# A change to a kernel

A Trainium2 kernel in raw Bass for eight cores. Each change is traced through the code before it is run; then its result is given, and at the end why.

## The inputs

From the reference program:

~~~python
D_MODEL = 2048
BATCH = 1
SEQ = 8192
DEPTH = 2
MEM_LEN = 256
HEAD_DIM = 128
N_MIX_HEADS = D_MODEL // HEAD_DIM
MEM_HEADS = 4
MEM_W = MEM_HEADS * HEAD_DIM
ATTN_GROUPS = ((128, 1), (512, 4), (2048, 16))
ATTN_HEADS = N_MIX_HEADS - MEM_HEADS
HEADS_PER_GROUP = ATTN_HEADS // len(ATTN_GROUPS)
ATTN_W = ATTN_HEADS * HEAD_DIM
ATTN_OUT_W = HEADS_PER_GROUP * HEAD_DIM
BLK = 128
SGU_GROUPS = ATTN_HEADS
SGU_GROUP_DIM = HEAD_DIM
SGU_W = SGU_GROUPS * SGU_GROUP_DIM
SGU_CHUNK = 128
ROT_DIM = HEAD_DIM // 4
ROPE_THETA = 500000.0
FFN_HIDDEN = ((8 * D_MODEL // 3 + 255) // 256) * 256
NORM_EPS = 1e-6
LN_EPS = 1e-5
NEG_INF = -1e30
kernel_name = 'hybrid_dilated_attn_gmlp_memory_trunk'
def setup_inputs(seed: int = 0) -> dict:
    key = jax.random.key(seed)
    ks = jax.random.split(key, 24)
    n_a = (DEPTH + 1) // 2
    n_b = DEPTH // 2
    def dense(k, shape, fan_in):
        return jax.random.normal(k, shape, jnp.float32) * (fan_in ** -0.5)
    def gain(k, shape):
        return 1.0 + 0.02 * jax.random.normal(k, shape, jnp.float32)
    def small(k, shape):
        return 0.02 * jax.random.normal(k, shape, jnp.float32)
    x = jax.random.normal(ks[0], (BATCH, SEQ, D_MODEL), jnp.float32)
    mem = jax.random.normal(ks[1], (BATCH, MEM_LEN, D_MODEL), jnp.float32)
    offset = jax.random.randint(ks[2], (BATCH, 1), 0, 4096, dtype=jnp.int32)
    positions = offset + jnp.arange(SEQ, dtype=jnp.int32)[None, :]
    return {
        'x': x,
        'mem': mem,
        'positions': positions,
        'mix_norm': gain(ks[3], (DEPTH, D_MODEL)),
        'mem_norm': gain(ks[4], (DEPTH, D_MODEL)),
        'w_mem_kv': dense(ks[5], (DEPTH, D_MODEL, 2 * MEM_W), D_MODEL),
        'ffn_norm': gain(ks[6], (DEPTH, D_MODEL)),
        'w_gate': dense(ks[7], (DEPTH, D_MODEL, FFN_HIDDEN), D_MODEL),
        'w_up': dense(ks[8], (DEPTH, D_MODEL, FFN_HIDDEN), D_MODEL),
        'w_down': dense(ks[9], (DEPTH, FFN_HIDDEN, D_MODEL), FFN_HIDDEN),
        'attn_w_in': dense(ks[10], (n_a, D_MODEL, 3 * ATTN_W + MEM_W), D_MODEL),
        'attn_w_out': dense(ks[11], (n_a, ATTN_OUT_W + MEM_W, D_MODEL), ATTN_OUT_W + MEM_W),
        'sgu_w_in': dense(ks[12], (n_b, D_MODEL, 2 * SGU_W + MEM_W), D_MODEL),
        'sgu_ln_g': gain(ks[13], (n_b, SGU_W)),
        'sgu_ln_b': small(ks[14], (n_b, SGU_W)),
        'sgu_w_spatial': dense(ks[15], (n_b, SGU_GROUPS, SGU_CHUNK, SGU_CHUNK), SGU_CHUNK),
        'sgu_b_spatial': gain(ks[16], (n_b, SGU_GROUPS, SGU_CHUNK)),
        'sgu_w_out': dense(ks[17], (n_b, SGU_W + MEM_W, D_MODEL), SGU_W + MEM_W),
        'final_norm': gain(ks[18], (D_MODEL,)),
    }
~~~

## The kernel

This version passes the check below. Parts that the changes do not touch are left out, as marked.

~~~python
import heapq
import numpy as np
import concourse.bass as bass
import concourse.mybir as mybir
from contextlib import ExitStack
from concourse.bass_utils import run_bass_kernel_spmd
F32 = mybir.dt.float32
BF16 = mybir.dt.bfloat16
F16 = mybir.dt.float16
I32 = mybir.dt.int32
AF = mybir.ActivationFunctionType
ALU = mybir.AluOpType
# ... lines 13 to 23 left out
class Op:
    __slots__ = ("eng", "ins", "wr", "dur", "deps", "raw", "prio", "slot", "cnt", "pos", "start",
                 "end", "cons", "after", "follow", "nd", "lat", "tbl", "waits", "sig", "clk", "ready")
class Prog:
# ... lines 28 to 43 left out
    def op(self, eng, ins, rd=(), wr=(), dur=0.3, slot=None, lat=0.12, tbl=None, prio=None, after=()):
# ... lines 45 to 80 left out
        o.after = list(after)
        o.follow = []
        assert all(a.eng == eng for a in o.after)
# ... lines 84 to 87 left out
    def schedule(self):
        for o in self.ops:
            o.nd = len(o.deps) + len(o.after)
            o.ready = 0.0
            for d in o.after:
# ... lines 93 to 159 left out
    def sync(self):
        know = {e: {} for e in ENGS}
        for o in self.glob:
# ... lines 163 to 178 left out
            for key, (val, d) in need.items():
                implied = False
                for key2, (val2, d2) in need.items():
                    if key2 != key and d2.clk.get(key, 0) >= val:
# ... lines 183 to 252 left out
    def r(self, lo=0, hi=None):
        hi = self.n if hi is None else hi
        return ("S", self.off + lo * self.es, self.off + hi * self.es)
# ... lines 256 to 277 left out
def build():
# ... lines 279 to 285 left out
    posr = din("posr", [128, 1024], I32)
# ... lines 287 to 323 left out
    tki = sb("tki", 130 * KB, 2 * KB, I32)
# ... lines 325 to 409 left out
    def spdma(f, rd, wr, slot, mb, **kw):
        return P.op("sp", f, rd, wr, mb / 0.33, slot=slot, **kw)
# ... lines 412 to 443 left out
    def interleave(a, b):
        na, nb = len(a), len(b)
        j = 0
        for i, f in enumerate(a):
            f()
            while j < nb and (j + 1) * na <= (i + 1) * nb:
                b[j]()
                j += 1
        while j < nb:
            b[j]()
            j += 1
# ... lines 455 to 458 left out
    spdma(lambda q: q.dma_start(out=gT.ap, in_=gT_d), [], [gT.r()], "c1", 0.1)
    spdma(lambda q: q.dma_start(out=invf, in_=invf_d), [], [kreg("invf")], "c3", 0.1)
    spdma(lambda q: q.dma_start(out=tki.ap, in_=posr[:, 0:512]), [], [tki.r()], "c5", 0.25)
    spdma(lambda q: q.dma_start(out=validb, in_=valid_d), [], [kreg("valid")], "c2", 0.1)
    spdma(lambda q: q.dma_start(out=lngb, in_=lngb_d), [], [kreg("lngb")], "c4", 0.1)
# ... lines 464 to 467 left out
    def angles():
        dve(lambda v: v.tensor_scalar(out=tang.ap, in0=tki.ap, scalar1=invf[:, 0:1], scalar2=None, op0=ALU.mult),
            [tki.r(), kreg("invf")], [tang.r()], 512)
        dve(lambda v: v.tensor_scalar(out=tcm.ap, in0=tang.ap, scalar1=float(np.pi / 2), scalar2=None, op0=ALU.add),
            [tang.r()], [tcm.r()], 512)
        for a in (tang, tcm):
            dve(lambda v, a=a: v.tensor_scalar(out=tki.ap, in0=a.ap, scalar1=float(1.0 / TWO_PI), scalar2=None, op0=ALU.mult),
                [a.r()], [tki.r()], 512)
            dve(lambda v: v.tensor_copy(out=tkf.ap, in_=tki.ap), [tki.r()], [tkf.r()], 512)
            for c_ in (C1, C2):
                dve(lambda v, a=a, c_=c_: v.scalar_tensor_tensor(out=a.ap, in0=tkf.ap, scalar=-c_, in1=a.ap, op0=ALU.mult, op1=ALU.add),
                    [tkf.r(), a.r()], [a.r()], 512)
            dve(lambda v, a=a: v.tensor_scalar(out=a.ap, in0=a.ap, scalar1=3.14159, scalar2=-3.14159, op0=ALU.min, op1=ALU.max),
                [a.r()], [a.r()], 512)
    def sines(bi):
        n, q, dst = XB[bi][2], QUAD[bi][0], tabs[bi]
        qs = slice(32 * q, 32 * q + 32)
        for lo, src, sc, rg in ((0, tcm, 1.0, []), (n, tang, invf[qs, 1:2], [kreg("invf")])):
            for j in range(4):
                act(lambda a, j=j, lo=lo, src=src, sc=sc: a.activation(out=dst.ap[32 * j:32 * j + 32, lo:lo + n], in_=src.ap[qs, 0:n], func=AF.Sin, scale=sc),
                    [src.r()] + rg, [dst.r(lo, lo + n)], n, tbl="sin")
# ... lines 489 to 492 left out
    def rotary(b, bi, parts):
        i = rot_i[0] % 2
        rot_i[0] += 1
        n, tab = XB[bi][2], tabs[bi]
# ... lines 497 to 532 left out
    def norm_T(src_of, n, g0, keep_rs=None, own=None):
# ... lines 534 to 547 left out
        def front(after=()):
            dmas = []
            for qd in range(4):
                dst = quarter(qd)
                dmas.append(pooldma(lambda g, dst=dst, qd=qd: g.dma_start(out=dst, in_=src_of(qd)), [],
                                    qreg(qd), f"x{sid}_{qd}", 4 * n * 512 / 1e6, after=after))
# ... lines 554 to 572 left out
    def x_src(bi):
        n = XB[bi][2]
        return lambda qd: xT[:, XOFF[bi] + qd * 4 * n: XOFF[bi] + (qd + 1) * 4 * n]
# ... lines 576 to 600 left out
    def halo_in(bi):
        n = XB[bi][2]
# ... lines 603 to 605 left out
        src = x_src(bi)
# ... lines 607 to 609 left out
        c0, nt = TILE0[bi], n // 128
# ... lines 611 to 615 left out
        def prep(qd):
            lo, hi = qd * 4 * n, (qd + 1) * 4 * n
            tmp = sqt[qd % 2 if bi in (1, 2, 3) else 0]
# ... lines 619 to 632 left out
    def halo_units(bi, hb):
        kind, _, n = XB[bi]
# ... lines 635 to 641 left out
        def v_out(b, tt):
            tile = TILE0[bi] + tt
# ... lines 644 to 662 left out
        def kunit(u):
            def f():
# ... lines 665 to 671 left out
                def tile(hd):
                    lo = hd * HALO + TILE0[bi] * 128
                    return KTh[lo:lo + n], [KTh.r(lo, lo + n)]
                if u == 0:
                    put.append(rotary(b, bi, 128))
# ... lines 677 to 683 left out
        return ([v_quarters] if bi < 2 else [vunit(t) for t in range(n // 128)]), [kunit(u) for u in range(4)]
# ... lines 685 to 693 left out
    def own_v(gi):
        units = []
        def unit(j):
            def f():
                ws = [weights(("v", gi, h), w0[W0_V[gi][h]]) for h in range(2)]
                b = nextbank(P0B)
                for hf in range(2):
                    pe([(lambda t, k=k, hf=hf: t.matmul(
                        bank(b), own_tile(hT[k * TOK:(k + 1) * TOK], gi, j), ws[hf][(k % 8) * 512:(k % 8 + 1) * 512],
                        start=(hf == 0 and k == 0), stop=(hf == 1 and k == 15))) for k in range(hf * 8, hf * 8 + 8)],
                       [ws[hf].r(), hT.r(hf * 8 * TOK, (hf + 1) * 8 * TOK)], [PB(b)], 512)
                lo = (gi * 8 + j) * 512
                act(lambda a: a.copy(out=Vo[lo:lo + 512], in_=bank(b)), [PB(b)], [Vo.r(lo, lo + 512)], 512)
            return f
        return [unit(j) for j in range(8)]
# ... lines 709 to 734 left out
        qk = QK[s % 2]
        units = []
        put = {}
        def unit(x, u, th):
            def f():
                pc, c = divmod(x * 3 + u, 2)
                w = weights(("qk", s, pc), w0[W0_S + s * 3 + pc])
                b = nextbank(OB)
                proj(b, 512, [(lambda t, k=k: t.matmul(
                    bank(b), w[k * 256 + c * 128:k * 256 + c * 128 + 128], hT[k * TOK + th * 512:k * TOK + th * 512 + 512],
                    start=(k == 0), stop=(k == 15))) for k in range(16)], [w.r()] + hT.r3(16, TOK, th * 512, th * 512 + 512))
                def tile(i):
                    row = x * 3 + i
                    lo = row * TOK
                    st = (1, 4, 8)[row // 2] if row % 2 else 16
                    m = 512 // st
                    dst = qk[lo:lo + TOK].rearrange("p (r m) -> p r m", r=st)[:, :, th * m:(th + 1) * m] if st > 1 else qk[lo + th * 512:lo + th * 512 + 512]
                    return dst, qk.r3(st, 2 * m, lo + th * m, lo + (th + 1) * m), st
                def copy(i, src, to):
                    dst, rg, st = tile(i)
                    copy_rows(b, 512, src, dst, rg, to, st)
                if u == 0:
                    put[x, th] = rotary(b, 6 + th, 96)
                    copy(2, 3, 1)
                    return
                copy(u - 1, None, 0)
                copy(2, 0, u + 1)
                put[x, th](u - 1, *tile(u - 1))
                if u == 2:
                    put[x, th](2, *tile(2))
            return f
        for x in range(2):
            for u in range(3):
                for th in range(2):
                    units.append(unit(x, u, th))
        return units
    def qm_units():
        def unit(m, th):
            def f():
                w = weights(("qm", m // 2), w0[W0_QM[m // 2]])
                c = m % 2
                b = nextbank(OB)
                proj(b, 512, [(lambda t, k=k: t.matmul(
                    bank(b), w[k * 256 + c * 128:k * 256 + c * 128 + 128], hT[k * TOK + th * 512:k * TOK + th * 512 + 512],
                    start=(k == 0), stop=(k == 15))) for k in range(16)], [w.r()] + hT.r3(16, TOK, th * 512, th * 512 + 512))
                lo = m * TOK + th * 512
                act(lambda a: a.copy(out=qmT[lo:lo + 512], in_=bank(b)), [PB(b)], [qmT.r(lo, lo + 512)], 512)
            return f
        return [unit(m, th) for m in range(4) for th in range(2)]
    OB = (0, 1)
    def xnorm(bi):
        kind, th, n = XB[bi]
        return norm_T(x_src(bi), n, 0, own=th if kind == "own" else None)
    H = [halo_in(bi) for bi in range(6)]
    def run(fs):
        for f in fs:
            f()
    parts = []
    for h in range(2):
        rb, ld = R.load(w0[W0_V[2][h]], at=PLAN["v", 2][h], parts=2)
        held["v", 2, h] = (rb, R.gen[rb.off // KB])
        parts += ld
    for qd in range(4):
        parts[qd]()
        H[0][1](qd)
    for h in range(2):
        weights(("k", 2, h), w0[W0_K[2][h]])
    WB = 7
    warm = [P.op("pe", lambda t: t.matmul(bank(WB), ones, wsrc.ap, start=True, stop=True), [ON_R, wsrc.r()], [], 0.43, prio=1e9)
            for _ in range(40)]
    angles()
    sines(0)
    run(H[0][2])
    for bi in (1, 2, 3):
        sines(bi)
    dve(lambda v: v.tensor_copy(out=vbf_h[:, 0:21], in_=validb), [kreg("valid")], [kreg("vbf")], 21)
    def loads(bi):
        return [H[bi][1](qd) for qd in range(4)]
    loads(1)
    v_, k_ = halo_units(0, H[0][0])
# ... lines 815 to 840 stand in the diff
    run(v_ + k_)
    nm = norm_T(lambda qd: memT_d[:, qd * 1024:(qd + 1) * 1024], 256, 64, keep_rs=rsm)
    nm[0]()
    mraw = nm[2]
    def mem1(k):
        sl = slice(k * 256, (k + 1) * 256)
        dve(lambda v: v.scalar_tensor_tensor(out=memT1p[sl], in0=mraw[sl], scalar=gT[80 + k:81 + k], in1=rsm.ap, op0=ALU.mult, op1=ALU.mult),
            [mraw.r(sl.start, sl.stop), rsm.r(), gT.r()], [memT1p.r(sl.start, sl.stop)], 256)
        nm[1][k]()
    v_, k_ = halo_units(5, H[5][0])
    ov = own_v(0)
    qk0 = qk_units(0)
    mu = mem_units(0, nm[2], memKTs[0], memVs[0])
    qm = qm_units()
    run(v_ + ov[0:4] + k_ + ov[4:8])
    interleave(qk0[0:8], [lambda k=k: mem1(k) for k in range(16)])
    spdma(lambda q: q.dma_start(out=m1x, in_=memT1p.ap), [memT1p.r()], [kreg("m1x")], "m1", 0.52)
    run(mu[0:4] + qk0[8:12] + qm[0:4] + mu[4:6] + qm[4:8])
    pt_i = [0]
    su_i = [0]
    mem_last = [None]
    pm_i = [0]
    ma_i = [0]
    def mem_attn(layer, m, q_ap, q_reg, dst, dst_regs):
        memKT, memV, pt = memKTs[layer], memVs[layer], pts[layer]
        if layer:
            scb, (accb, denb) = (4, 5), (6, 7)
            rv, rr = rdm.ap, rdm.r()
            shp = lambda a: a.rearrange("p (a t) -> p a t", t=128)
        else:
            scb, (accb, denb) = (2, 3), ((4, 5), (6, 7))[ma_i[0] % 2]
            ro = (ma_i[0] % 2) * 512
            rv, rr = rden0[ro:ro + 512], rden0.r(ro, ro + 512)
            shp = lambda a: a
        ma_i[0] += 1
        pp = []
        for mt in range(2):
            sb_ = nextbank(scb)
            p = pt[pt_i[0] % len(pt)]
            pt_i[0] += 1
            pp.append(p)
            pe([lambda t, sb_=sb_, mt=mt: t.matmul(bank(sb_), memKT[m * 256 + mt * 128:m * 256 + mt * 128 + 128], q_ap, start=True, stop=True)],
               [memKT.r(m * 256, m * 256 + 256)] + q_reg, [PB(sb_)], 512)
            act(lambda a, sb_=sb_, p=p: a.activation(out=p.ap, in_=bank(sb_), func=AF.Exp, scale=128 ** -0.5), [PB(sb_)], [p.r()], 512, tbl="exp")
        for mt in range(2):
            pe([lambda t, mt=mt: t.matmul(bank(accb), memV[mt * 512 + m * 128:mt * 512 + m * 128 + 128], pp[mt].ap, start=(mt == 0), stop=(mt == 1)),
                lambda t, mt=mt: t.matmul(bank(denb), ones, pp[mt].ap, start=(mt == 0), stop=(mt == 1))],
               [memV.r(), pp[mt].r(), ON_R], [PB(accb), PB(denb)], 512)
        act(lambda a: a.activation(out=rv, in_=bank(denb), func=AF.Ln), [PB(denb)], [rr], 512, tbl="exp")
        mem_last[0] = act(lambda a: a.activation(out=rv, in_=rv, func=AF.Exp, scale=-1.0), [rr], [rr], 512, tbl="exp")
        i0 = shp(bank(accb))
        i1 = shp(rv)
        dve(lambda v: v.tensor_tensor(out=dst, in0=i0, in1=i1, op=ALU.mult), [PB(accb), rr], dst_regs, 512)
    for m in range(4):
        for th in range(2):
            lo = m * TOK + th * 512
            la = (4 + m) * TOK + th * 512
            mem_attn(0, m, qmT[lo:lo + 512], [qmT.r(lo, lo + 512)], attnT[la:la + 512], [attnT.r(la, la + 512)])
    accA = psall[:, 4:6, :].rearrange("p a b -> p (a b)")
    denA = psall[:, 6:8, :].rearrange("p a b -> p (a b)")
    def attend(s):
        qk, pt, rden = QK[s % 2], pts[0], rden0
        Q = [qk[gi * 2 * TOK:gi * 2 * TOK + TOK] for gi in range(3)]
        K = [qk[(gi * 2 + 1) * TOK:(gi * 2 + 2) * TOK] for gi in range(3)]
        touched = set()
        state = {"prev": None}
        def kv_h(tile):
            lo, lv = s * HALO + tile * 128, (3 - s) * HALO + tile * 128
            return (KTh[lo:lo + 128], Vh[lv:lv + 128], vbf_h[:, tile:tile + 1].to_broadcast([128, 128]), [KTh.r(lo, lo + 128)],
                    [Vh.r(lv, lv + 128), kreg("vbf")], tile)
        def kv_o(gi, j):
            lo = (gi * 8 + j) * 512 + (3 - s) * 128
            return (K[gi][:, j * 128:(j + 1) * 128], Vo[lo:lo + 128], ones, [], [Vo.r(lo, lo + 128), ON_R], None)
        def batch(gi, items, masks):
            sb_ = nextbank((2, 3))
            p = pt[pt_i[0] % 3]
            pt_i[0] += 1
            q = pm[pm_i[0] % 2]
            pm_i[0] += 1
            mm = []
# ... lines 921 to 996 left out
    def x_load(t, after=()):
        spdma(lambda q: q.dma_start(out=xs[t * DM:(t + 1) * DM], in_=xo[t * 128:(t + 1) * 128, :]), list(after),
# ... lines 999 to 1034 left out
    def rs_of(last, bias):
        (ms, ms_r), (bi, bi_r) = last, bias
        rs, rs_r = stat()
        act(lambda a: a.activation(out=rs, in_=ms, func=AF.Ln, bias=bi), [ms_r, bi_r], [rs_r], 1, tbl="exp")
# ... lines 1039 to 1114 left out
    def ffn(layer, tiles_done, half_done):
# ... lines 1116 to 1163 left out
        def mem1_kv(x):
            w = bufs["m", x]
            def one(c):
                b = 6 + c
                if x < 2:
# ... lines 1169 to 1172 left out
                    spdma(lambda q: q.dma_start(out=mk1d[:, m * 256:(m + 1) * 256], in_=so), [sr], [kreg(f"mk1d{m}")], f"mk{c}", 0.07)
                else:
# ... lines 1175 to 1177 left out
                    if x == 3:
                        mv = mst[1][c]
                        act(lambda a: a.copy(out=mv.ap, in_=bank(b)), [PB(b)], [mv.r()], 512)
                        spdma(lambda q: q.dma_start(out=mv1d[:, c * 512:(c + 1) * 512], in_=mv.ap), [mv.r()], [kreg(f"mv1d{c}")], f"mk{c}", 0.13)
# ... lines 1182 to 1195 left out
        def steps(p):
# ... lines 1197 to 1240 left out
            def f7():
                prod(X, w, 2, sq_(2), False, True)
                hidden(0, bank(X), PB(X), st["u0"])
                spdma(lambda q: q.dma_start(out=hid[:, :, p * 256:(p + 1) * 256].rearrange("t p c -> p t c"),
                                            in_=sb_.ap.rearrange("p (t c) -> p t c", t=4)), [sb_.r()], [kreg(f"hid{p}")], f"h{p % 4}", 0.3)
            return [f1, f2, f3, f4, f5, f6, f7]
        U = {(g, tp): (sb(f"u{layer}_{g}_{tp}", int(UPLACE[layer][g][tp][0] * KB), DGROUPS[g][1] * 512, F16, unit_arena(UPLACE[layer][g][tp][0] * KB)),
# ... lines 1248 to 1252 left out
        def unit_want(g, tp):
            f0, G = DGROUPS[g]
            u, v_ = U[g, tp]
# ... lines 1256 to 1258 left out
            s_ = [v_[i * n:(i + 1) * n].rearrange("p (k q) -> p k q", q=128) for i in range(3)]
            sr = [v_.r(i * n, (i + 1) * n) for i in range(3)]
            r = {(kh, h): uq(u, G, kh, h) for kh in range(2) for h in range(2)}
            def load():
                spdma(lambda q: q.dma_start(out=u.ap, in_=hid[tp][:, f0 * 256:(f0 + G) * 256]),
# ... lines 1264 to 1274 left out
            want(("U1", g, tp), v_, 0, n, [("U", g, tp)], s1)
            want(("U2", g, tp), v_, n, 2 * n, [("U1", g, tp)], s23)
            want(("U3", g, tp), v_, 2 * n, 3 * n, [("U2", g, tp)], s4)
# ... lines 1278 to 1345 left out
        if layer == 0:
            spdma(lambda q: q.dma_start(out=memT1.ap, in_=m1x), [kreg("m1x")], [memT1.r()], "m1", 0.52)
# ... lines 1348 to 1546 left out
    spdma(lambda q: q.dma_start(out=memKTs[1].ap, in_=mk1d), [kreg(f"mk1d{m}") for m in range(4)], [memKTs[1].r()], "m1", 0.26)
    spdma(lambda q: q.dma_start(out=memVs[1].ap, in_=mv1d), [kreg(f"mv1d{m}") for m in range(2)], [memVs[1].r()], "m2", 0.26)
# ... lines 1549 to 1584 left out
    def piece_u(w, rows, gated):
# ... lines 1586 to 1606 left out
        def out(c, th, src, src_r, s_=None):
# ... lines 1608 to 1619 left out
            act(lambda a: a.activation(out=u.ap, in_=src, func=AF.Gelu), [src_r], [u.r()], 512, tbl="gelu", after=[mem_last[0]])
# ... lines 1621 to 1649 left out
    def l1_tables():
        spdma(lambda q: q.dma_start(out=Btab.ap, in_=bsp_d), [], [Btab.r()], "l1b", 0.8)
# ... lines 1652 to 1701 left out
    def half1(tp, fits):
# ... lines 1703 to 1705 left out
        if tp == 3:
            fits(gfin)
            spdma(lambda q: q.dma_start(out=gfin.ap, in_=gfin_d), [], [gfin.r()], "gf", 1.05)
# ... lines 1709 to 1713 left out
    def done1(tp, fits):
        for t in (2 * tp + 1, 2 * tp):
            rs, rs_r = rs_of(sq_part(t, junkB[1], 1024, 2048), ea[t])
            for h in range(2):
# ... lines 1718 to 1724 left out
                spdma(lambda q, xa=xa, t=t, h=h: q.dma_start(out=y[t * 128:(t + 1) * 128, h * 1024:(h + 1) * 1024], in_=xa),
# ... lines 1726 to 1834 left out
def kernel(**inp):
# ... lines 1836 to 1840 left out
    for c in range(NCORES):
# ... lines 1842 to 1862 left out
        m["posr"] = np.ascontiguousarray(np.repeat(pr, 32, axis=0))
# ... lines 1864 to 1868 left out
~~~

## The check

Each version is built for the chip and then run in the instruction-level simulator with its race detector on. The run must end, and the outputs must be finite and agree with the reference within bounds. A version can fail by a data race, a semaphore race, a deadlock, NaN or inf, wrong values, a read of memory that it has not written, or a refusal by the build. The simulator fills memory that was never written with NaN and refuses most reads of bytes that still belong to an earlier tile.

## Change 1, to the kernel above

~~~diff
--- before.py
+++ after.py
@@ -815,26 +815,27 @@
     v1_, k1_ = halo_units(1, H[1][0])
     run(v_)
     interleave(k_, H[1][2])
-    spdma(lambda q: q.dma_start(out=tki.ap, in_=posr[:, 512:1024]), [], [tki.r()], "c5", 0.25)
-    angles()
-    for bi in (4, 5, 6, 7):
-        sines(bi)
     run(v1_)
     no0, no1 = xnorm(6), xnorm(7)
-    d2 = loads(2)
-    no0[0](after=d2[3:])
+    loads(2)
     v2_, k2_ = halo_units(2, H[2][0])
-    interleave(k1_ + v2_, H[2][2] + no0[1][:10])
+    interleave(k1_, H[2][2])
+    run(v2_)
     d3 = loads(3)
-    no1[0](after=d3[3:])
     pooldma(lambda g: g.dma_start(out=masks.ap, in_=cmat_d[:, 384:1600]), [], [masks.r()], "c7", 0.62)
     pooldma(lambda g: g.dma_start(out=cm[128:256], in_=cmat_d[:, 256:384]), [], [OW_R], "c0", 0.1)
     pooldma(lambda g: g.dma_start(out=idh.ap, in_=cmat_d[:, 0:128]), [], [idh.r()], "c6", 0.1)
     v_, k_ = halo_units(3, H[3][0])
-    interleave(k2_ + v_, H[3][2] + no0[1][10:] + no1[1][:5])
-    interleave(k_, no1[1][5:])
+    run(H[3][2])
+    no0[0](after=d3[3:])
+    no1[0](after=d3[3:])
+    interleave(k2_ + v_ + k_, no0[1] + no1[1])
     loads(4)
-    interleave(own_v(2), H[4][2])
+    spdma(lambda q: q.dma_start(out=tki.ap, in_=posr[:, 512:1024]), [], [tki.r()], "c5", 0.25)
+    angles()
+    ov = own_v(2)
+    interleave(ov[0:4], [lambda b=b: sines(b) for b in (4, 5, 6, 7)])
+    interleave(ov[4:8], H[4][2])
     loads(5)
     interleave(own_v(1), H[5][2])
     v_, k_ = halo_units(4, H[4][0])
~~~

### Trace

1. The diff, in order.
- Removed after `interleave(k_, H[1][2])`: the `tki` reload from `posr[:, 512:1024]` on slot "c5", `angles()` (writes `tang`, `tcm`, `tki`, `tkf`) and `sines` for 4 to 7 (writes `tabs[4..7]`).
- `no0[0](after=d2[3:])` goes. `no0[1][:10]` leaves the interleave with `H[2][2]`, and `v2_` now runs alone.
- `no1[0](after=d3[3:])` moves below the three constant loads (`masks`, `cm[128:256]`, `idh`). `H[3][2]` runs alone, then both fronts are issued after `d3[3:]`.
- `k2_ + v_ + k_` is interleaved with `no0[1] + no1[1]`.
- After `loads(4)`: the `tki` reload, `angles()`, then `own_v(2)` split 4 and 4, the first half with `sines(4..7)`, the second with `H[4][2]`.

2. Who reads the moved tables first? `rotary(b, bi, ...)` takes `tab = tabs[bi]`. Halo groups 1, 2 and 3 read `tabs[1..3]`, written by the unchanged `for bi in (1, 2, 3): sines(bi)`. `tabs[4]` is read by `halo_units(4, ...)`, made after `own_v(1)`. `tabs[5]` is read by `halo_units(5, ...)`, later still. `tabs[6]` and `tabs[7]` are read by `rotary(b, 6 + th, 96)` in `qk_units`, last. All four writes are now inside the first half of `own_v(2)`, ahead of every one of those reads.

3. Does the interleave run all four `sines`? Here na = 4 and nb = 4. At i = 0 the test (0+1)*4 <= 1*4 holds once, so `b[0]` runs; i = 3 runs `b[3]`. The lambda binds `b=b`, giving 4, 5, 6, 7. The second call is 4 units against `H[4][2]`, and the trailing `while j < nb` drains any remainder. No unit is lost.

4. Are the halo and norm units each run once? `k1_` with `H[2][2]`, then `v2_`; then `k2_ + v_ + k_` with the full `no0[1] + no1[1]`. Before, the slices were `[:10]`, `[10:]`, `[:5]`, `[5:]`, the same lists in whole. `H[2][2]` precedes `v2_`, which reads its normalized tile, and `H[3][2]` precedes `v_` of group 3.

5. Is `after=` legal? `assert all(a.eng == eng for a in o.after)` needs pool operations. `loads(3)` returns `H[3][1](qd)` for four quarters, and the earlier code passed `d3[3:]` to `no1[0]`, whose front issues by `pooldma`. `no0` comes from the same `xnorm` and uses the same front. The edges point backward in program order, so they close no cycle. The dropped `d2[3:]` edge was queue order for bandwidth; data edges come from the declared regions.

6. Can the two own fronts be outstanding together? Formerly `no1[0]` was called with `no0[1][10:]` still pending, so the later quarters of `no0` coexisted with `no1`. Now units 0 to 9 of `no0` are also pending when `no1[0]` is issued. If `no1` reused the early quarters of `no0`, its loads would replace data still needed. The call passes `own=th`, and the slot name `f"x{sid}_{qd}"` varies by source, but the `quarter` lines are left out. What is printed shows no collision, yet does not exclude one.

7. Is the weight order disturbed? `weights(...)` and `nextbank(P0B)` are called inside units. The unit order is v1, k1, v2, k2, v3, k3, own_v(2), as before: only norm work moves between them. The `held` generations therefore see the same sequence of weight requests. Bank reuse is declared through `PB(b)`.

8. Does the reload of `tki` race with the first set of angles? The DMA declares write `tki.r()`; the first `angles()` declares reads and writes of `tki.r()`, so the reload waits. `tang` and `tcm` are overwritten only after `sines(0..3)`, whose reads are declared by `src.r()`. Slot "c5" has its earlier transfer consumed by the first `angles()`, which the new DMA follows through the data edge.

9. Do the `angles` scratch buffers overwrite live data at the new time? `tki` occupies 130 to 132 KiB, and `tang`, `tcm`, `tkf` are placed on left-out lines. Newly written earlier than this scratch are `hT` from both own norms, the constants `masks`, `cm` and `idh`, and the raw quarters of `loads(4)`. An alias would be ordered by regions but would overwrite live data, and the simulator refuses most reads of bytes that another tile has written over. For halo staging there is partial evidence: `H[0][1](qd)` was loaded before the first `angles()` and consumed by `run(H[0][2])` after it, so halo-0 staging and scratch coexist. For `hT` and the constants, no printed offset places them at 130 KiB, and no printed offset clears them.

10. Do the sines fit next to `own_v(2)`? For j = 0 to 3, lo = (16 + j) * 512, so `Vo` elements 8192 to 10239 are written while `tang` and `tcm` are live. The offset of `Vo` is left out, so this stays with step 9. PSUM is unaffected, because sines read and write SBUF only. Operands and engines are those already used: the Trainium skill page on ScalarE allows immediates or `[128,1]` pointer operands for scale, and `invf[qs, 1:2]` has that per-partition form.

11. Can scratch `sqt[1]` harm anything? `prep` uses `qd % 2` for bi 1, 2, 3 and only slot 0 for bi 4. `H[2][2]` and `H[3][2]` now run before the second `angles()`, and bi 4 runs after the sines. Temporaries therefore end before the scratch starts, even if they alias.

12. Weighing. Counts, table reads, engine edges and weight order all close. The riskiest new access is the late write to `tki`, `tang`, `tcm` and `tkf` after `hT`, `masks` and the `loads(4)` quarters are written. The printed lines that bear on it are the declared regions, which order it, and the earlier coexistence with halo-0 staging. A hidden overlap would most likely give a refused read rather than a race. No printed line shows such an overlap, so the forecast is a pass, with that doubt left.

Verdict before the run: it passes the check (chance of passing: 66 in 100).

### Result

The version passed the check. It also gave the right result on a Trainium2 chip.

## Why change 1 passed

A near version read memory that it had not written, or went out of bounds:

~~~text
RuntimeError: Attempt to read data for sbuf tensor rsh_106 (id: 69) accessed memory that's uninitialized
~~~

From that version to this one:

~~~diff
--- before.py
+++ after.py
@@ -820,5 +820,6 @@
     loads(2)
     v2_, k2_ = halo_units(2, H[2][0])
-    interleave(k1_ + v2_, H[2][2])
+    interleave(k1_, H[2][2])
+    run(v2_)
     d3 = loads(3)
     pooldma(lambda g: g.dma_start(out=masks.ap, in_=cmat_d[:, 384:1600]), [], [masks.r()], "c7", 0.62)
~~~

The weak point is emission order: `interleave(a, b)` calls `f()` first and then releases `b` units in proportion. The body of `op` is largely left out, but the message fits dependencies formed over operations already recorded: a reader recorded before its writer then does not wait for it.

The near version had `interleave(k1_ + v2_, H[2][2])`. This spread the norm units of halo group 2 across the whole list, and the last of them came after the last `v2_` unit, because `(j + 1) * na <= (i + 1) * nb` holds for j = nb - 1 only at i = na - 1. The run stopped on an uninitialized read of `rsh_106`. By its name this is likely the halo group's row scale, read by a `v2_` unit ahead of the unit that writes it; the message does not name the pair.

This version has `interleave(k1_, H[2][2])` and then `run(v2_)`. The inner loop releases the last `H[2][2]` unit after the last `k1_` unit, so every `H[2][2]` unit is emitted before any `v2_` unit. For group 3, `run(H[3][2])` likewise precedes `interleave(k2_ + v_ + k_, no0[1] + no1[1])`.

The kernel before the change also mixed `k1_ + v2_` with `H[2][2]`, but ten units of `no0[1]` followed in the second list, which pulled the `H[2][2]` units earlier. `k1_` has four units, but the lengths of `v2_` and `H[2][2]` are not printed, so the exact margin is unknown. The rule comes from the code of `interleave` and the message.

The trace in hindsight. Step 4 decided it with "`H[2][2]` precedes `v2_`, which reads its normalized tile", but in one line, without testing `interleave` on the earlier mixed list. Step 12 instead ranked the late `tki`, `tang`, `tcm` and `tkf` writes as the riskiest access. Step 7 says that only norm work moves between the weight-using units, which is false: the `tki` reload, `angles()` and the four `sines` also move, from before `v1_` to after `k_` of group 3. They request no weights in the printed code, so its conclusion about weight order stands. Step 9's list of newly earlier writes also leaves out the key and value outputs of halo groups 1 to 3. Steps 6, 9, 10 and 11 rested on left-out placements and on the left-out body of `prep`; step 5's "queue order for bandwidth" was a guess. The pass shows no wrong value from the quarters of `no0` and `no1`, or from the scratch against `hT`, `masks` and `Vo`, in this build.

To carry over. When units are regrouped in a proportional interleave, check that every unit writing a value is emitted before the first unit reading it. Removing units that followed the writers in the second list delays the writers that remain.
